# A change to a kernel

A Trainium2 kernel in raw Bass. Each change is traced through the code before it is run; then its result is given, and at the end why.

## The inputs

From the reference program:

~~~python
D_MODEL = 1024
BATCH = 1
SEQ = 256
DEPTH = 1
DEC_BATCH = 8
DEC_SEQ = 8
PAST_LEN = 1024
PAGE_SIZE = 128
HEAD_DIM = 64
A_Q_HEADS = D_MODEL // HEAD_DIM
A_KV_HEADS = A_Q_HEADS // 4
A_GROUP = A_Q_HEADS // A_KV_HEADS
WINDOW = 128
R_HEADS = 8
R_DK = D_MODEL // (2 * R_HEADS)
R_DV = D_MODEL // R_HEADS
R_CHUNK = 128
ROPE_BASE = 10000.0
C_CHUNK = 128
C_GROUPS = 8
C_GROUP_WIDTH = D_MODEL // C_GROUPS
N_EXPERTS = 32
TOP_K = 4
D_FF = D_MODEL
SWIGLU_LIMIT = 7.0
SWIGLU_ALPHA = 1.702
MOE_BLOCK = 128
EPS = 1e-6
IN_SPLITS = (A_Q_HEADS * HEAD_DIM, A_KV_HEADS * HEAD_DIM, A_KV_HEADS * HEAD_DIM,
             R_HEADS * R_DK, R_HEADS * R_DK, R_HEADS * R_DV, R_HEADS * R_DV,
             D_MODEL, D_MODEL, 3 * D_MODEL)
kernel_name = 'hybrid_swa_retention_gmlp_moe_step'
_drawn_inputs = setup_inputs
def setup_inputs(seed: int = 0) -> dict:
    key = jax.random.key(seed)
    ks = iter(jax.random.split(key, 40))
    def nrm(shape, scale):
        return jax.random.normal(next(ks), shape, jnp.float32) * scale
    D = D_MODEL
    w_buf = min(WINDOW, PAST_LEN)
    d_in = sum(IN_SPLITS)
    return {
        'x_prompt': nrm((BATCH, SEQ, D), 1.0),
        'x_sample': nrm((DEC_BATCH, DEC_SEQ, D), 1.0),
        'c_prompt': nrm((BATCH, D), 1.0),
        'c_sample': nrm((DEC_BATCH, D), 1.0),
        'cache_attn_k': nrm((DEPTH, DEC_BATCH, w_buf, A_KV_HEADS, HEAD_DIM), 1.0),
        'cache_attn_v': nrm((DEPTH, DEC_BATCH, w_buf, A_KV_HEADS, HEAD_DIM), 1.0),
        'state_retention': nrm((DEPTH, DEC_BATCH, R_HEADS, R_DK, R_DV), 0.5),
        'ln_mix_g': 1.0 + nrm((DEPTH, D), 0.02),
        'ln_ffn_g': 1.0 + nrm((DEPTH, D), 0.02),
        'w_ada': nrm((DEPTH, D, 6 * D), 0.5 * D ** -0.5),
        'b_ada': nrm((DEPTH, 6 * D), 0.02),
        'w_in': nrm((DEPTH, D, d_in), D ** -0.5),
        'b_gate': nrm((DEPTH, 3 * D), 0.1),
        'q_norm_g': 1.0 + nrm((DEPTH, HEAD_DIM), 0.02),
        'k_norm_g': 1.0 + nrm((DEPTH, HEAD_DIM), 0.02),
        'attn_sinks': nrm((DEPTH, A_Q_HEADS), 0.5),
        'ret_norm_g': 1.0 + nrm((DEPTH, D), 0.02),
        'gm_ln_g': 1.0 + nrm((DEPTH, D), 0.02),
        'gm_ln_b': nrm((DEPTH, D), 0.02),
        'gm_ws': nrm((DEPTH, C_GROUPS, C_CHUNK, C_CHUNK), C_CHUNK ** -0.5),
        'gm_bs': 1.0 + nrm((DEPTH, C_GROUPS, C_CHUNK), 0.02),
        'w_out': nrm((DEPTH, D, D), D ** -0.5),
        'router_w': nrm((DEPTH, D, N_EXPERTS), D ** -0.5),
        'router_b': nrm((DEPTH, N_EXPERTS), 0.01),
        'moe_w1': nrm((DEPTH, N_EXPERTS, D, 2 * D_FF), D ** -0.5),
        'moe_b1': nrm((DEPTH, N_EXPERTS, 2 * D_FF), 0.01),
        'moe_w2': nrm((DEPTH, N_EXPERTS, D_FF, D), D_FF ** -0.5),
        'moe_b2': nrm((DEPTH, N_EXPERTS, D), 0.01),
    }
def setup_inputs(seed=0):
    import zlib
    import numpy as np
    out = dict(_drawn_inputs(seed))
    spreads = {}
    factors = {'cache_attn_k': 2.859,
     'ln_ffn_g': 3.441,
     'b_gate': 4.664,
     'q_norm_g': 21.714,
     'k_norm_g': 8.02,
     'attn_sinks': 200.0,
     'ret_norm_g': 7.629,
     'gm_ln_g': 24.006,
     'gm_ln_b': 24.16,
     'gm_bs': 8.0,
     'router_b': 7.165,
     'moe_b1': 8.0,
     'moe_b2': 64.0}
    for name, (base, spread) in spreads.items():
        noise = np.random.default_rng([zlib.crc32(name.encode()), seed]).standard_normal(out[name].shape)
        drawn = base * np.exp(spread * noise) if base else spread * noise
        out[name] = jnp.asarray(drawn.astype(out[name].dtype))
    for name, factor in factors.items():
        out[name] = (out[name] * factor).astype(out[name].dtype)
    return out
~~~

## The kernel

This version passes the check below. Parts that the changes do not touch are left out, as marked.

~~~python
import numpy as np
import concourse.bass as bass
from concourse import mybir
from concourse.alu_op_type import AluOpType as ALU
ACT = mybir.ActivationFunctionType
AX = mybir.AxisListType
FP32 = mybir.dt.float32
I32 = mybir.dt.int32
U32 = mybir.dt.uint32
P = 128
D = 1024
KD = D // P
HALF = 512
BATCH_S, STEPS = 8, 8
SEQ = 256
TOKENS = SEQ + BATCH_S * STEPS
ROWS = [P, P, TOKENS - 2 * P]
# ... lines 18 to 21 left out
NEXP, TOPK = 32, 4
# ... lines 23 to 29 left out
ADA_UNITS, IN_UNITS, OUT_UNITS = 12, 19, 2
DENSE_UNITS = ADA_UNITS + IN_UNITS + OUT_UNITS
AQ0, AQ1, AKV, CU0, CU1, CV0, CV1, RQ, RK, RV0, RV1, GA0, GA1, GC0, GC1, RG0, RG1, GB0, GB1 = range(IN_UNITS)
# ... lines 33 to 41 left out
BLOCK = 64
# ... lines 43 to 53 left out
PARAM_WIDTHS = [("k_gain", 256), ("sinks", 16), ("sink_rows", 1), ("q_gain", 1), ("router_b", 32),
                ("mix_bias", 8), ("mix_bias_s", 8)]
PARAM_AT = {}
PARAM_COLS = 0
# ... lines 58 to 64 stand in the diff
AUX += ["ada4", "ada5", "kT0", "kT1", "kT2"]
for _t in range(2):
    AUX += [f"qT{_t}{q}" for q in range(4)]
    for _g in range(KVH):
        AUX += [f"sc{_t}{_g}{k}" for k in range(_t + 1)]
        AUX += [f"ada{6 + 4 * _t + _g}"] if 4 * _t + _g < 6 else []
# ... lines 71 to 76 left out
for _t in range(2):
    for _h in range(2):
        AUX += [f"rqT{_t}{_h}", f"rkT{_t}{_h}", f"ra{_t}{_h}", f"ro{_t}{_h}"]
    AUX += [f"rs{_t}{_h}" for _h in range(2)]
AUX += ["rqT2", "rkT2", "ra2", "ro2"]
for _b in range(BATCH_S):
    AUX += [f"ri{_b}", f"rs2{_b}0", f"rs2{_b}1"]
# ... lines 84 to 91 stand in the diff
    with ExitStack() as ctx:
        build(nc, ctx, ins, outs)
def build(nc, ctx, ins, outs):
    def sb(name, shape, dt=FP32):
        return ctx.enter_context(nc.sbuf_tensor(name, shape, dt))
    def sem(name):
        return ctx.enter_context(nc.semaphore(name))
    ring = sb("ring", [P, SLOTS, 4096])
    xT = sb("xT", [P, KD, TOKENS])
    R = sb("R", [P, 3, D])
    T = sb("T", [P, 3, D])
    U = sb("U", [P, 3, D])
    V = sb("V", [P, 3, D])
    W = sb("W", [P, 3, D])
    spare = ring[:, DENSE_SLOTS:SLOTS, :].rearrange("p s c -> p (s c)")
    XQK, XV, XC, XG = (spare[:, n * 3 * D:(n + 1) * 3 * D].rearrange("p (t d) -> p t d", t=3) for n in range(4))
# ... lines 108 to 115 left out
    ps = ctx.enter_context(nc.psum_tensor("ps", [P, 8, HALF], FP32))
# ... lines 117 to 129 left out
    def cut(at, *shape):
        size = int(np.prod(shape))
        assert at + size <= ARENA, (at, size)
        v = arena[:, at:at + size]
        if len(shape) == 2:
            v = v.rearrange("p (a b) -> p a b", a=shape[0])
        if len(shape) == 3:
            v = v.rearrange("p (a b c) -> p a b c", a=shape[0], b=shape[1])
        return v
# ... lines 139 to 167 left out
    gate_e = cut(352, 3, NEXP)
    slot_of = cut(448, 3, NEXP)
# ... lines 170 to 174 left out
    pick = cut(832, 3, BLOCK)
    pick_gate = cut(1024, 3, 2, BLOCK)
    sel_now = cut(1408, 2, 3)
    xgT = cut(1536, 4, 2, BLOCK)
    actT = cut(2048, 4, 2, BLOCK)
    gateT = cut(2560, 3 * P)
    y_blk = cut(2944, HALF)
    g_cut = cut(3456, HALF)
    g_act = cut(3968, HALF)
    u_cut = cut(4480, HALF)
    h_act = cut(4992, HALF)
    b1_rows = W[:, 0, :]
    passed = cut(3456, 2, NEXP)
    hot = cut(3456, 3, TOPK * NEXP)
    hot_gate = cut(3968, 3, TOPK * NEXP)
    top = cut(4480, 3, 8)
    top_at = cut(4512, 3, 8)
# ... lines 192 to 200 stand in the diff
        "c_in", "x_in", "consts_in", "params_in", "mod_bias_in", "ln_mix_in"))
    gm_in, gate_bias_in, ret_gain_in, ln_ffn_in, x_again_in, router_in, b2_in = map(sem, (
        "gm_in", "gate_bias_in", "ret_gain_in", "ln_ffn_in", "x_again_in", "router_in", "b2_in"))
    state_in = [sem(f"state_in{i}") for i in range(2)]
    cache_in = [sem(f"cache_in{i}") for i in range(2)]
    b1_in = [sem(f"b1_in{i}") for i in range(2)]
    stored, kv_stored, gmlp_stored, retention_stored, stat_clean, ga_used, gmlp_merged, scaled, merged = map(sem, ("stored", "kv_stored", "gmlp_stored", "retention_stored", "stat_clean", "ga_used", "gmlp_merged", "scaled", "merged"))
    silu_done, squared, mean_sq, sqrt_done, select_in = map(sem, (
        "silu_done", "squared", "mean_sq", "sqrt_done", "select_in"))
    tr_ready, xT_ready, z_ready, z_used, gates_ready, diag_ready = map(sem, (
        "tr_ready", "xT_ready", "z_ready", "z_used", "gates_ready", "diag_ready"))
    aux_ready = sem("aux_ready")
    aux_used = [sem(f"aux_used{i}") for i in range(AUX_BANKS)]
    dve_step, pool_step, act_step = sem("dve_step"), sem("pool_step"), sem("act_step")
    var_ready, cv_ready, mixw_ready, gmlp_done, gate_biased, gate_ready = map(sem, (
# ... lines 216 to 222 stand in the diff
        "x1_ready", "top_ready", "top_exp", "routed", "table_ready", "moe_init"))
    (picked, gates_picked, gathered, xg_ready, g_ready, g_cut_ready, g_act_ready, u_ready, act_ready, actT_done,
     actT_ready, gateT_done, gateT_ready, y_done, y_ready, added, final_ready, moe_step) = map(sem, (
        "picked", "gates_picked", "gathered", "xg_ready", "g_ready", "g_cut_ready", "g_act_ready", "u_ready",
        "act_ready", "actT_done", "actT_ready", "gateT_done", "gateT_ready", "y_done", "y_ready", "added",
        "final_ready", "moe_step"))
    scattered, xg_rows, turned = sem("scattered"), sem("xg_rows"), sem("turned")
    block = ctx.enter_context(nc.Block())
    def aux_bank(name):
        return ps[:, AUX_FIRST + AUX_AT[name] % AUX_BANKS, :]
    def aux_filled(eng, name):
        eng.wait_ge(aux_ready, AUX_AT[name] + 1)
    def aux_taken(eng, name):
        n = AUX_AT[name]
        eng.wait_ge(aux_used[n % AUX_BANKS], n // AUX_BANKS + 1)
    def used(name):
        return aux_used[AUX_AT[name] % AUX_BANKS]
    def unit_arrived(eng, u):
        eng.wait_ge(unit_in[u % DENSE_SLOTS], 16 * (u // DENSE_SLOTS + 1))
    def unit_consumed(eng, u):
        kind, n = DENSE_ORDER[u]
        if kind == "ada":
            eng.wait_ge(aux_ready, AUX_AT[f"ada{n}"] + 1)
        else:
            eng.wait_ge(z_ready, 3 * (n + 1))
    def z_banks(idx):
# ... lines 249 to 255 stand in the diff
    def _(sp):
        def load_unit(u):
            if u >= DENSE_SLOTS:
                unit_consumed(sp, u - DENSE_SLOTS)
            sp.dma_start(ring[:, u % DENSE_SLOTS, :], ins["w_dense"][u, :, :]).then_inc(unit_in[u % DENSE_SLOTS], 16)
        sp.dma_start(silu_c, ins["c"]).then_inc(c_in, 16)
        load_unit(0)
        for j in range(4):
            sp.dma_start(mod_bias[32 * j:32 * j + 32], ins["b_ada"][j].partition_broadcast(32)).then_inc(mod_bias_in, 16)
        load_unit(1)
        sp.dma_start(R[:, 0:2, :], ins["x_prompt"].rearrange("(t p) d -> p t d", p=P)).then_inc(x_in, 16)
        sp.dma_start(R[0:64, 2, :], ins["x_sample"]).then_inc(x_in, 16)
        sp.dma_start(consts[:, 0:FIRST_CONSTS], ins["consts"][:, 0:FIRST_CONSTS]).then_inc(select_in, 16)
        sp.dma_start(ln_gain, ins["ln_mix_g"].partition_broadcast(P)).then_inc(ln_mix_in, 16)
# ... lines 270 to 272 left out
        sp.dma_start(consts[:, FIRST_CONSTS:], ins["consts"][:, FIRST_CONSTS:]).then_inc(consts_in, 16)
        for u in range(5, DENSE_UNITS):
            load_unit(u)
        for j in (0, 3, 4, 5, 1, 2):
            if j < DENSE_SLOTS:
                unit_consumed(sp, DENSE_UNITS - DENSE_SLOTS + j)
            elif j == DENSE_SLOTS:
                sp.wait_ge(merged, 3)
            sp.dma_start(ring[:, j, :], ins["w_moe"][0, j, :, :]).then_inc(unit_in[j], 16)
        sp.wait_ge(table_ready, 1)
        for n in range(2):
            sp.dma_start(W[0:1, n, :], ins["b1"][0:1, n, :]).then_inc(b1_in[n], 16)
        with sp.Fori(1, NEXP) as e:
            before = sp.value_load(table_i[0:1, bass.ds(MAX_BLOCKS + 1 + e, 1)], min_val=1, max_val=MAX_BLOCKS)
            for j in range(EXPERT_UNITS):
                sp.wait_ge(unit_used, EXPERT_UNITS * before + j)
                sp.dma_start(ring[:, j, :], ins["w_moe"][bass.ds(e, 1), j, :, :].rearrange("a p n -> p (a n)")).then_inc(unit_in[j], 16)
                if j in (1, 3):
                    sp.dma_start(W[0:1, j // 2, :], ins["b1"][bass.ds(e, 1), j // 2, :]).then_inc(b1_in[j // 2], 16)
# ... lines 292 to 297 left out
        sp.wait_ge(retention_stored, 16)
        sp.wait_ge(state_stored, 16 * BATCH_S)
    @block.gpsimd
    def _(pool):
# ... lines 302 to 324 left out
        def add_gate_bias(buf, half, chunk, n):
            pool.wait_ge(gate_bias_in, 16 * n)
            pool.wait_ge(z_used, 4 * (chunk + 1))
            for t, r in enumerate(ROWS):
                v = buf[0:r, t, HALF * half:HALF * half + HALF]
                nc.gpsimd.tensor_tensor(v, v, gate_bias[0:r], ALU.add).then_inc(gate_biased, 1)
            pool.wait_ge(gate_biased, 3 * n)
        def load_state(b):
            pool.dma_start(V[0:64, b % 2, :].rearrange("p (h e) -> p h e", h=RH),
                           ins["state"][b].rearrange("h d e -> d h e")).then_inc(state_in[b % 2], 16)
# ... lines 335 to 341 left out
        nc.gpsimd.tensor_tensor(mixT, mixT, const("causal").unsqueeze(1).to_broadcast([P, GG, 128]), ALU.mult).then_inc(mixw_ready, 1)
        nc.gpsimd.tensor_tensor(mixT_s[0:64], mixT_s[0:64], const("blockcausal")[0:64].unsqueeze(1).to_broadcast([64, GG, 64]), ALU.mult).then_inc(mixw_ready, 1)
        pool.wait_ge(z_used, 4 * (GA1 + 1))
        for t, r in enumerate(ROWS):
            nc.gpsimd.tensor_tensor(XG[0:r, t, :], XG[0:r, t, :], gate_bias_a[0:r], ALU.add).then_inc(gate_biased, 1)
        pool.wait_ge(cv_ready, 3)
        pool.dma_start(outs["sample_gmlp_v"], XC[0:64, 2, :]).then_inc(gmlp_stored, 16)
# ... lines 349 to 353 left out
        pool.dma_start(ret_gain, ins["ret_norm_g"].partition_broadcast(P)).then_inc(ret_gain_in, 16)
        for b in range(BATCH_S):
# ... lines 356 to 363 left out
            if b >= 1:
                pool.wait_ge(new_state, 2 * b)
                pool.dma_start(outs["sample_retention"][b - 1].rearrange("h d e -> d h e"),
                               V[0:64, 2, :].rearrange("p (h e) -> p h e", h=RH)).then_inc(state_stored, 16)
            if b == 2:
                pool.wait_ge(z_used, 4 * (RG1 + 1))
                pool.wait_ge(ret_gain_in, 16)
                for t, r in enumerate(ROWS):
                    nc.gpsimd.tensor_tensor(XG[0:r, t, :], XG[0:r, t, :], ret_gain[0:r], ALU.mult).then_inc(silu_scaled, 1)
# ... lines 373 to 379 stand in the diff
        pool.dma_start(outs["prompt_retention"].rearrange("h d e -> d h e"), state[0:64]).then_inc(retention_stored, 16)
        pool.dma_start(ln_ffn, ins["ln_ffn_g"].partition_broadcast(P)).then_inc(ln_ffn_in, 16)
        pool.wait_ge(gmlp_merged, 3)
        pool.dma_start(R[:, 0:2, :], ins["x_prompt"].rearrange("(t p) d -> p t d", p=P)).then_inc(x_again_in, 16)
# ... lines 384 to 399 stand in the diff
        into = {AQ0: (R, 0, ACT.Copy), AQ1: (R, HALF, ACT.Copy), AKV: (V, 0, ACT.Copy),
                CU0: (W, 0, ACT.Gelu_apprx_tanh), CU1: (W, HALF, ACT.Gelu_apprx_tanh),
                CV0: (XC, 0, ACT.Gelu_apprx_tanh), CV1: (XC, HALF, ACT.Gelu_apprx_tanh),
                RQ: (XQK, 0, ACT.Copy), RK: (XQK, HALF, ACT.Copy), RV0: (XV, 0, ACT.Copy), RV1: (XV, HALF, ACT.Copy),
                GA0: (XG, 0, ACT.Copy), GA1: (XG, HALF, ACT.Copy), GC0: (R, 0, ACT.Copy), GC1: (R, HALF, ACT.Copy),
                RG0: (XG, 0, ACT.Silu), RG1: (XG, HALF, ACT.Silu), GB0: (XC, 0, ACT.Copy), GB1: (XC, HALF, ACT.Copy),
                IN_UNITS: (W, 0, ACT.Copy), IN_UNITS + 1: (W, HALF, ACT.Copy)}
        z_pieces = iter(range(3 * (IN_UNITS + OUT_UNITS)))
        def take_pieces(count):
            for _ in range(count):
                n = next(z_pieces)
                idx, t = divmod(n, 3)
                buf, c0, func = into[idx]
                if n == 3 * RG0:
                    act.wait_ge(ga_used, 3)
                if n == 3 * GB0:
                    act.wait_ge(gmlp_stored, 16)
                for src, tile, c, w in z_banks(idx):
                    if tile == t:
                        act.wait_ge(z_ready, n + 1)
                        A(buf[0:ROWS[t], t, c0 + c:c0 + c + w], src, func).then_inc(z_used, 1)
        def gate(buf, biased, per_tile):
            for t, r in enumerate(ROWS):
                act.wait_ge(gate_biased, biased + t + 1)
                A(buf[0:r, t, :], buf[0:r, t, :], ACT.Sigmoid).then_inc(gate_ready, 1)
        act.wait_ge(c_in, 16)
        A(silu_c, silu_c, ACT.Silu).then_inc(silu_done, 1)
        act.wait_ge(x_in, 32)
        act.wait_ge(stat_clean, 1)
        for t in (2, 0, 1):
            A(W[0:ROWS[t], t, :], R[0:ROWS[t], t, :], ACT.Square, accum_out=stat[0:ROWS[t], t:t + 1]).then_inc(squared, 1)
# ... lines 431 to 438 left out
        def take_kT(t):
            name = f"kT{t}"
            aux_filled(act, name)
            A(kTa[0:64, :, t * P:t * P + ROWS[t]], aux_bank(name)[0:64, 0:4 * ROWS[t]].rearrange("p (h m) -> p h m", h=4), ACT.Copy).then_inc(used(name), 1)
# ... lines 443 to 464 left out
        for t in range(2):
            take_qT(t)
            for g in range(KVH):
                softmax(4, P * (t + 1))
                take_pieces(2)
                for k in range(t + 1):
                    name = f"pT{t}{g}{k}"
                    aux_filled(act, name)
                    A(pT[:, k, :], aux_bank(name), ACT.Copy).then_inc(used(name), 1)
        take_qT(2)
        for b in range(BATCH_S):
# ... lines 476 to 480 left out
            A(pT[:, 0, 0:P], aux_bank(name)[:, 0:P], ACT.Copy).then_inc(used(name), 1)
            name = f"pv2{b}"
            aux_filled(act, name)
            A(oT[0:64, :, b * STEPS:(b + 1) * STEPS], aux_bank(name)[0:64, 0:P].rearrange("p (h t) -> p h t", h=QH), ACT.Copy).then_inc(used(name), 1)
        for h in range(2):
            name = f"oback{h}"
            aux_filled(act, name)
            A(T[0:64, 2, HALF * h:HALF * h + HALF], aux_bank(name)[0:64], ACT.Copy).then_inc(used(name), 1)
# ... lines 489 to 491 left out
        for t in range(2):
            for h in range(2):
                for src, dst in (("rqT", rqT), ("rkT", rkT)):
                    name = f"{src}{t}{h}"
                    aux_filled(act, name)
                    A(dst[0:64, 4 * h:4 * h + 4, :], aux_bank(name)[0:64].rearrange("p (h m) -> p h m", h=4), ACT.Copy).then_inc(used(name), 1)
# ... lines 498 to 500 left out
                A(U[:, t, HALF * h:HALF * h + HALF], aux_bank(name), ACT.Copy).then_inc(used(name), 1)
        for name, dst in (("rqT2", rqT), ("rkT2", rkT)):
            aux_filled(act, name)
            A(dst[0:64, :, 0:64], aux_bank(name)[0:64].rearrange("p (h m) -> p h m", h=8), ACT.Copy).then_inc(used(name), 1)
        take_pieces(2)
        aux_filled(act, "ro2")
        A(ro_s, aux_bank("ro2"), ACT.Copy).then_inc(used("ro2"), 1)
        gate(R, 6, 1)
        def square_heads(t):
            act.wait_ge(head_centred, t + 1)
            if t:
                act.wait_ge(mean_sq, 8 + t)
            A(squares[0:ROWS[t]], U[0:ROWS[t], t, :], ACT.Square).then_inc(head_squared, 1)
            sqrt_of(stat[:, 16:24], 9 + t)
        for b in range(BATCH_S):
# ... lines 516 to 554 stand in the diff
        def take_turned(i):
            act.wait_ge(turned, i)
# ... lines 557 to 565 stand in the diff
            A(g_act, g_cut, ACT.Gelu_apprx_sigmoid).then_inc(g_act_ready, 1)
            take_gathered(i + 1)
            act.wait_ge(actT_done, i)
            A(actT, ps[:, 4, :].rearrange("p (c a s) -> p c a s", c=4, a=2), ACT.Copy).then_inc(actT_ready, 1)
            act.wait_ge(gateT_done, i)
            act.wait_ge(scattered, 3 * i)
            A(gateT[:, 0:TOKENS], ps[:, 5, 0:TOKENS], ACT.Copy).then_inc(gateT_ready, 1)
            take_turned(i + 1)
            act.wait_ge(unit_used, EXPERT_UNITS * i + 5)
            A(y_blk, ps[:, 2, :], ACT.Copy).then_inc(y_ready, 1)
    @block.vector
    def _(dve):
        X = nc.vector
        counts = {}
        def done(ins, signal=dve_step):
            counts[signal.name] = counts.get(signal.name, 0) + 1
            ins.then_inc(signal, 1)
            dve.wait_ge(signal, counts[signal.name])
        def rows(v, r, *shape):
            return v[0:r].to_broadcast([r, *shape])
        done(X.memset(stat[:, :], 1.0), stat_clean)
        def add_ada_bias(n):
            name = f"ada{n}"
            aux_filled(dve, name)
            X.tensor_tensor(mod[:, n, :], aux_bank(name)[:, 0:128], mod_bias[:, n // 4, 128 * (n % 4):128 * (n % 4) + 128], ALU.add).then_inc(used(name), 1)
# ... lines 591 to 594 left out
        def scale_gain(gain, n):
            for s, (out, r) in gains.items():
                for h in range(2):
                    name = f"gain{n}{s}{h}"
                    cols = slice(HALF * h, HALF * h + HALF)
                    aux_filled(dve, name)
                    X.scalar_tensor_tensor(out=out[:, cols], in0=aux_bank(name)[0:r], scalar=1.0, in1=gain[0:r, cols],
                                           op0=ALU.add, op1=ALU.mult).then_inc(used(name), 1)
# ... lines 603 to 609 left out
        def shift(n):
            for x, tiles in (("s0", (2,)), ("s1", (2,)), ("p0", (0, 1)), ("p1", (0, 1))):
                name = f"shift{n}{x}"
                cols = slice(HALF * int(x[1]), HALF * int(x[1]) + HALF)
                aux_filled(dve, name)
                for t in tiles:
                    r = ROWS[t]
                    ins = X.tensor_tensor(T[0:r, t, cols], W[0:r, t, cols], aux_bank(name)[0:r], ALU.add)
# ... lines 618 to 768 left out
        X.tensor_tensor(ra[0:64, 0, :].rearrange("p (h m) -> p h m", h=8), aux_bank("ra2")[0:64].rearrange("p (h m) -> p h m", h=8),
                        const("blockcausal")[0:64].unsqueeze(1).to_broadcast([64, 8, 64]), ALU.mult).then_inc(used("ra2"), 1)
# ... lines 771 to 782 left out
        def merge_gmlp(t):
            r = ROWS[t]
            dve.wait_ge(gate_ready, 3 + t + 1)
# ... lines 786 to 792 left out
        for b in range(BATCH_S):
            if b:
                dve.wait_ge(state_stored, 16 * b)
# ... lines 796 to 798 left out
            X.tensor_tensor(mine, aux_bank(name)[:, 0:64].rearrange("p (h t) -> p h t", h=RH), mine, ALU.add).then_inc(used(name), 1)
            for h in range(2):
# ... lines 801 to 804 left out
                X.tensor_tensor(new, aux_bank(name)[0:64], st, ALU.add).then_inc(used(name), 1)
                aux_taken(dve, name)
                n4 = new.rearrange("p (h e) -> p h e", h=4)
                done(X.tensor_tensor(n4, n4, const("chunk_decay")[0:64, 8 + 4 * h:12 + 4 * h].unsqueeze(2).to_broadcast([64, 4, RDV]), ALU.mult), new_state)
            if b in (1, 3):
                aux_taken(dve, f"ro{b // 2}0")
                aux_taken(dve, f"ro{b // 2}1")
                head_norm(b // 2)
            if b in (0, 2, 4):
# ... lines 814 to 827 stand in the diff
        dve.wait_ge(ln_ffn_in, 16)
        scale_gain(ln_ffn, 1)
        for h in range(2):
            cols = slice(HALF * h, HALF * h + HALF)
            for t, r in enumerate(ROWS):
# ... lines 833 to 837 left out
        normalise()
        shift(1)
        for x in HALVES:
            aux_taken(dve, f"shift1{x}")
# ... lines 842 to 850 stand in the diff
            X.tensor_tensor(logits[0:r, t, :], aux_bank(name)[0:r, 0:NEXP], param("router_b")[0:r], ALU.add).then_inc(used(name), 1)
        for t in range(3):
            aux_taken(dve, f"lg{t}")
            done(X.max(top[:, t, :], logits[:, t, :]))
        done(X.tensor_tensor(top_gate, top[:, :, 0:TOPK], top[:, :, 0:1].to_broadcast([P, 3, TOPK]), ALU.subtract), top_ready)
        for t in range(3):
            done(X.max_index(top_i[:, t, :], top[:, t, :], logits[:, t, :]))
        done(X.tensor_copy(top_at, top_i[:, :, :]))
        choices = [P, 3, TOPK, NEXP]
        hot4 = hot.rearrange("p t (k e) -> p t k e", k=TOPK)
        hot_gate4 = hot_gate.rearrange("p t (k e) -> p t k e", k=TOPK)
# ... lines 862 to 873 stand in the diff
        aux_taken(dve, "cnt")
        done(X.tensor_scalar(n_of, counted, float(BLOCK), 1.0, ALU.is_gt, ALU.add))
        for m in range(2, TOKENS // BLOCK):
            done(X.scalar_tensor_tensor(out=n_of, in0=counted, scalar=float(BLOCK * m), in1=n_of, op0=ALU.is_gt, op1=ALU.add))
        done(X.tensor_tensor_scan(out=cum_of, data0=ones[:, 0:NEXP], data1=n_of, initial=0.0, op0=ALU.mult, op1=ALU.add))
# ... lines 879 to 883 left out
        done(X.tensor_tensor(table_rows, ident[:, 0:MAX_BLOCKS].unsqueeze(1).to_broadcast([P, 2, MAX_BLOCKS]),
                             of_block.unsqueeze(2).to_broadcast([P, 2, MAX_BLOCKS]), ALU.mult), diag_ready)
        for t, r in enumerate(ROWS):
            name = f"pos{t}"
            aux_filled(dve, name)
            s = slot_of[0:r, t, :]
# ... lines 890 to 895 stand in the diff
        X.tensor_copy(table_i[0:1, 0:MAX_BLOCKS], table[0:1, 0, :]).then_inc(used("table"), 1)
# ... lines 897 to 910 stand in the diff
            dve.wait_ge(unit_used, EXPERT_UNITS * i - 1)
            X.tensor_tensor(pick_gate, pick.unsqueeze(2).to_broadcast([P, 3, 2, BLOCK]),
                            sel_now[:, 1, :].unsqueeze(2).unsqueeze(3).to_broadcast([P, 3, 2, BLOCK]), ALU.mult).then_inc(gates_picked, 1)
# ... lines 914 to 920 stand in the diff
            X.tensor_scalar(u_cut, ps[:, 1, :], LIMIT, -LIMIT, ALU.min, ALU.max).then_inc(dve_step, 1)
            dve.wait_ge(dve_step, i + counts["dve_step"])
            dve.wait_ge(g_act_ready, i)
            X.scalar_tensor_tensor(out=h_act, in0=u_cut, scalar=1.0, in1=g_act, op0=ALU.add, op1=ALU.mult).then_inc(act_ready, 1)
            for t, r in enumerate(ROWS):
                dve.wait_ge(scattered, 3 * i + t - 2)
                both = U[0:r, t, :].rearrange("p (a b) -> p a b", a=2)
                X.tensor_tensor(both, ps[0:r, 6:8, :], both, ALU.add).then_inc(added, 1)
        for t, r in enumerate(ROWS):
            dve.wait_ge(scattered, 3 * n_blocks + t + 1)
            both = U[0:r, t, :].rearrange("p (a b) -> p a b", a=2)
            X.tensor_tensor(both, ps[0:r, 6:8, :], both, ALU.add).then_inc(added, 1)
            dve.wait_ge(added, 3 * n_blocks + t + 2)
            X.tensor_tensor(U[0:r, t, :], U[0:r, t, :], V[0:r, 2 if t == 2 else 0, :], ALU.mult).then_inc(scaled, 1)
            dve.wait_ge(scaled, t + 1)
            X.tensor_tensor(R[0:r, t, :], R[0:r, t, :], U[0:r, t, :], ALU.add).then_inc(final_ready, 1)
    @block.tensor
    def _(pe):
        mm = nc.tensor.matmul
        def tr(out, in_, r, **kw):
            return nc.tensor.transpose(out, in_, ident[0:r, 0:r], **kw)
        def aux_free(name):
            n = AUX_AT[name]
            if n >= AUX_BANKS:
                pe.wait_ge(aux_used[n % AUX_BANKS], n // AUX_BANKS)
        def modulation(n):
# ... lines 947 to 954 left out
            last.then_inc(aux_ready, 1)
        def spread(n, bank, cols, r):
            for j in range(4):
                last = mm(bank[0:r, 128 * j:128 * j + 128], select[:, j, cols:cols + r], mod[:, n, :], start=True, stop=True)
            return last
        def spread_halves(kind, first, halves):
            for x in halves:
                name = f"{kind}{x}"
                aux_free(name)
                cols, r = (P, 64) if x[0] == "s" else (0, P)
                spread(first + int(x[1]), aux_bank(name), cols, r).then_inc(aux_ready, 1)
        def shifted(n):
            def ready(t, k0):
# ... lines 968 to 980 stand in the diff
                idx, t = divmod(next(z_pieces), 3)
                u = proj_unit(idx)
                wv = ring[:, u % DENSE_SLOTS, :].rearrange("p (k c) -> p k c", k=KD)
                banks = z_banks(idx)
                if t == 0:
                    unit_arrived(pe, u)
                    if idx >= 2:
                        pe.wait_ge(z_used, 4 * (idx - 1))
                if t < 2:
                    for k in range(KD):
                        last = mm(banks[t][0], xT[:, k, t * P:t * P + P], wv[:, k, :], start=(k == 0), stop=(k == KD - 1))
                else:
                    if idx >= 1:
                        pe.wait_ge(z_used, 4 * idx)
                    for k in range(KD):
                        for a in range(2):
                            last = mm(banks[2 + a][0], xT[:, k, 2 * P:TOKENS], wv[:, k, 256 * a:256 * a + 256],
# ... lines 998 to 1007 stand in the diff
        transpose_all(T, TR_NORM, shifted(0), 0)
        pe.wait_ge(xT_ready, 5)
        project(9)
# ... lines 1011 to 1013 left out
        for t, r in enumerate(ROWS):
# ... lines 1015 to 1019 left out
            last.then_inc(aux_ready, 1)
        def transpose_queries(t):
            n, r = (2, 64) if t == 2 else (4, P)
            for q in range(n):
# ... lines 1024 to 1028 left out
                last.then_inc(aux_ready, 1)
# ... lines 1030 to 1034 left out
        for t in range(2):
            transpose_queries(t)
            for g in range(KVH):
                for k in range(t + 1):
# ... lines 1039 to 1044 left out
                    last.then_inc(aux_ready, 1)
# ... lines 1046 to 1111 left out
        for t in range(2):
# ... lines 1113 to 1141 left out
            for h in range(2):
# ... lines 1143 to 1148 left out
                last.then_inc(aux_ready, 1)
        for name, c0 in (("rqT2", 0), ("rkT2", HALF)):
# ... lines 1151 to 1153 left out
            last.then_inc(aux_ready, 1)
# ... lines 1155 to 1160 left out
        last.then_inc(aux_ready, 1)
# ... lines 1162 to 1166 left out
        last.then_inc(aux_ready, 1)
        for b in range(BATCH_S):
# ... lines 1169 to 1174 left out
            last.then_inc(aux_ready, 1)
            pe.wait_ge(kd_ready, b + 1)
            for h in range(2):
# ... lines 1178 to 1183 left out
                last.then_inc(aux_ready, 1)
            project(SAMPLE_PIECES[b])
        aux_taken(pe, f"ri{BATCH_S - 1}")
        for h in range(2):
            name = f"rback{h}"
            aux_free(name)
            for n in range(4):
# ... lines 1191 to 1202 stand in the diff
        pe.wait_ge(router_in, 16)
        for t, r in enumerate(ROWS):
            name = f"lg{t}"
            aux_free(name)
# ... lines 1207 to 1213 stand in the diff
            last = mm(aux_bank("cnt")[:, 0:NEXP], ones[0:r, :], select_e[0:r, s, :], start=(s == 0), stop=(s == 2))
        last.then_inc(aux_ready, 1)
        for t, r in enumerate(ROWS):
            name = f"pos{t}"
            aux_free(name)
            for s in range(t + 1):
# ... lines 1220 to 1243 stand in the diff
                for a in range(2):
                    last = mm(ps[64 * a:64 * a + 64, 3, :], pick[0:r, t, :], T[0:r, t, HALF * a:HALF * a + HALF],
                              start=(t == 0), stop=(t == 2), skip_group_check=True)
            last.then_inc(gathered, 1)
# ... lines 1248 to 1252 left out
        def scatter(n, t):
            pe.wait_ge(added, 3 * n + t - 2)
            for a in range(2):
                last = mm(ps[:, 6 + a, :], gateT[64 * a:64 * a + 64, t * P:(t + 1) * P], y_blk[64 * a:64 * a + 64, :], start=True, stop=True)
# ... lines 1257 to 1265 stand in the diff
            e = pe.value_load(table_i[0:1, bass.ds(i - 1, 1)], min_val=0, max_val=NEXP - 1)
            pe.wait_ge(xg_ready, i)
            for half in range(2):
                for j in (2 * half, 2 * half + 1):
# ... lines 1270 to 1283 left out
            pe.wait_ge(gateT_ready, i)
# ... lines 1285 to 1390 left out
def kernel(**inputs):
# ... lines 1392 to 1395 left out
    ins = {name: nc.dram_tensor("in_" + name, a.shape, mybir.dt.from_np(a.dtype), kind="ExternalInput").ap() for name, a in arrays.items()}
# ... lines 1397 to 1406 left out
~~~

## The check

Each version is built for the chip and then run in the instruction-level simulator with its race detector on. The run must end, and the outputs must be finite and agree with the reference within bounds. A version can fail by a data race, a semaphore race, a deadlock, NaN or inf, wrong values, a read of memory that it has not written, or a refusal by the build. The simulator fills memory that was never written with NaN and refuses most reads of bytes that still belong to an earlier tile.

## Change 1, to the kernel above

~~~diff
--- before.py
+++ after.py
@@ -58,7 +58,7 @@
 for _name, _width in PARAM_WIDTHS:
     PARAM_AT[_name] = (PARAM_COLS, PARAM_COLS + _width)
     PARAM_COLS += _width
-SAMPLE_PIECES = [2, 1, 1, 1, 1, 1, 1, 0]
+SAMPLE_PIECES = [2, 2, 1, 1, 1, 1, 0, 0]
 AUX_FIRST, AUX_BANKS = 5, 3
 HALVES = ["s0", "s1", "p0", "p1"]
 AUX = ["ada2", "ada3"] + [f"gain0{x}" for x in HALVES] + ["ada0", "ada1"] + [f"shift0{x}" for x in HALVES]
@@ -84,8 +84,7 @@
 AUX += ["rback0", "rback1"]
 AUX += [f"g1{s}{h}" for s in "ps" for h in range(2)]
 AUX += [f"gain1{x}" for x in HALVES] + [f"shift1{x}" for x in HALVES]
-AUX += ["lg0", "lg1", "lg2"] + [f"g2{s}{h}" for s in "ps" for h in range(2)]
-AUX += ["cnt", "pos0", "pos1", "pos2", "gT", "b2a0", "b2a1", "b2b0", "b2b1", "b2c0", "b2c1", "table"]
+AUX += ["lg0", "lg1", "lg2", "cnt", "pos0", "pos1", "pos2", "table", "gT"]
 AUX_AT = {name: n for n, name in enumerate(AUX)}
 def hybrid_step_kernel(nc, ins, outs):
     from contextlib import ExitStack
@@ -192,9 +191,7 @@
     top_gate = cut(4544, 3, TOPK)
     top_sum = cut(4560, 3)
     table_rows = cut(4608, 2, MAX_BLOCKS)
-    b2_sb = W[:, 2, :]
     xg_s = W[:, 2, 0:HALF]
-    gates_T = xT[0:NEXP, 0, :]
     unit_in = [sem(f"unit_in{s}") for s in range(SLOTS)]
     unit_used = sem("unit_used")
     c_in, x_in, consts_in, params_in, mod_bias_in, ln_mix_in = map(sem, (
@@ -216,7 +213,8 @@
         "var_ready", "cv_ready", "mixw_ready", "gmlp_done", "gate_biased", "gate_ready"))
     roped, scores_masked, state_ready, kd_ready, inter_added, head_centred, head_squared, silu_scaled, new_state = map(sem, (
         "roped", "scores_masked", "state_ready", "kd_ready", "inter_added", "head_centred", "head_squared", "silu_scaled", "new_state"))
-    state_stored = sem("state_stored")
+    state_stored, gate2_ready, gate2_taken, y_clean, sum_clean = map(sem, (
+        "state_stored", "gate2_ready", "gate2_taken", "y_clean", "sum_clean"))
     ret_scaled, qk_normed, max_ready, exp_done, probs_ready, v_free = map(sem, (
         "ret_scaled", "qk_normed", "max_ready", "exp_done", "probs_ready", "v_free"))
     x1_ready, top_ready, top_exp, routed, table_ready, moe_init = map(sem, (
@@ -249,7 +247,7 @@
         s = idx % 2
         return [(ps[:, s, :], 0, 0, HALF), (ps[:, 2 + s, :], 1, 0, HALF),
                 (ps[0:64, 4, 0:256], 2, 0, 256), (ps[64:128, 4, 0:256], 2, 256, 256)]
-    TR_BANKS = [4, 0, 1, 2, 3]
+    TR_BANKS = [4, 0, 1, 3, 2]
     TR_NORM = [(2, 0, 8), (0, 0, 4), (1, 0, 4), (0, 4, 4), (1, 4, 4)]
     TR_MERGED = [(0, 0, 4), (0, 4, 4), (1, 0, 4), (1, 4, 4), (2, 0, 8)]
     @block.sync
@@ -373,7 +371,8 @@
             if b == 5:
                 add_gate_bias(XC, 0, GB0, 4)
                 load_gate_bias(1, 1)
-        add_gate_bias(XC, 1, GB1, 5)
+            if b == 6:
+                add_gate_bias(XC, 1, GB1, 5)
         pool.wait_ge(new_state, 2 * BATCH_S)
         pool.dma_start(outs["sample_retention"][BATCH_S - 1].rearrange("h d e -> d h e"),
                        V[0:64, 2, :].rearrange("p (h e) -> p h e", h=RH)).then_inc(state_stored, 16)
@@ -384,16 +383,22 @@
         pool.dma_start(R[0:64, 2, :], ins["x_sample"]).then_inc(x_again_in, 16)
         pool.wait_ge(merged, 3)
         pool.dma_start(router_w, ins["router_w"]).then_inc(router_in, 16)
+        pool.wait_ge(retention_stored, 16)
+        nc.gpsimd.memset(y_blk, 0.0).then_inc(y_clean, 1)
+        pool.wait_ge(y_clean, 1)
+        for a in range(2):
+            pool.dma_start(y_blk[64 * a:64 * a + NEXP], ins["b2"][:, HALF * a:HALF * a + HALF]).then_inc(b2_in, 16)
         aux_taken(pool, "shift1p1")
-        pool.dma_start(b2_sb[0:NEXP], ins["b2"]).then_inc(b2_in, 16)
+        nc.gpsimd.memset(U[:, :, :], 0.0).then_inc(sum_clean, 1)
     @block.scalar
     def _(act):
         A = nc.scalar.activation
         def sqrt_of(cols, n, r=P):
             act.wait_ge(mean_sq, n)
             A(cols, cols, ACT.Sqrt).then_inc(sqrt_done, 1)
-        def take_transposed(n, parts):
-            for q, (t, k0, nk) in enumerate(parts):
+        def take_transposed(n, parts, first=0, last=5):
+            for q in range(first, last):
+                t, k0, nk = parts[q]
                 act.wait_ge(tr_ready, 5 * n + q + 1)
                 r = ROWS[t]
                 A(xT[:, k0:k0 + nk, t * P:t * P + r], ps[:, TR_BANKS[q], :].rearrange("p (k m) -> p k m", m=r), ACT.Copy).then_inc(xT_ready, 1)
@@ -516,39 +521,32 @@
             take_pieces(SAMPLE_PIECES[b])
             if b in (1, 3):
                 square_heads(b // 2)
+        gate(XC, 12, 1)
         for h in range(2):
             name = f"rback{h}"
             aux_filled(act, name)
             A(U[0:64, 2, HALF * h:HALF * h + HALF], aux_bank(name)[0:64], ACT.Copy).then_inc(used(name), 1)
         square_heads(2)
-        gate(XC, 12, 1)
-        take_transposed(1, TR_MERGED)
+        take_transposed(1, TR_MERGED, 0, 4)
         act.wait_ge(state_stored, 16 * BATCH_S)
         for s, rows, t in (("p", P, 0), ("s", 64, 2)):
             for h in range(2):
                 name = f"g1{s}{h}"
                 aux_filled(act, name)
                 A(V[0:rows, t, HALF * h:HALF * h + HALF], aux_bank(name)[0:rows], ACT.Copy).then_inc(used(name), 1)
-        for t, pieces in enumerate((5, 1, 0)):
+        take_pieces(2)
+        take_transposed(1, TR_MERGED, 4)
+        for t, pieces in enumerate((3, 1, 0)):
             take_pieces(pieces)
             act.wait_ge(x1_ready, t + 1)
             A(W[0:ROWS[t], t, :], R[0:ROWS[t], t, :], ACT.Square, accum_out=stat[0:ROWS[t], t:t + 1]).then_inc(squared, 1)
         sqrt_of(stat[:, 0:3], 12)
         take_transposed(2, TR_NORM)
-        for s, rows, t in (("p", P, 0), ("s", 64, 2)):
-            for h in range(2):
-                name = f"g2{s}{h}"
-                aux_filled(act, name)
-                A(V[0:rows, t, HALF * h:HALF * h + HALF], aux_bank(name)[0:rows], ACT.Copy).then_inc(used(name), 1)
         act.wait_ge(top_ready, 1)
         A(top_gate, top_gate, ACT.Exp).then_inc(top_exp, 1)
-        aux_filled(act, "gT")
-        A(gates_T[:, 0:TOKENS], aux_bank("gT")[0:NEXP, 0:TOKENS], ACT.Copy).then_inc(used("gT"), 1)
-        for t, r in enumerate(ROWS):
-            for h in range(2):
-                name = f"b2{'abc'[t]}{h}"
-                aux_filled(act, name)
-                A(U[0:r, t, HALF * h:HALF * h + HALF], aux_bank(name)[0:r], ACT.Copy).then_inc(used(name), 1)
+        for bank, (rows, t) in enumerate(((P, 0), (P, 0), (64, 2), (64, 2))):
+            act.wait_ge(gate2_ready, bank + 1)
+            A(V[0:rows, t, HALF * (bank % 2):HALF * (bank % 2) + HALF], ps[0:rows, bank, :], ACT.Copy).then_inc(gate2_taken, 1)
         def take_gathered(i):
             act.wait_ge(gathered, i)
             A(xg_s, ps[:, 3, :], ACT.Copy).then_inc(xg_rows, 1)
@@ -557,9 +555,12 @@
             A(xgT, ps[:, 3, :].rearrange("p (c a s) -> p c a s", c=4, a=2), ACT.Copy).then_inc(xg_ready, 1)
         take_gathered(1)
         take_turned(1)
-        act.wait_ge(moe_init, 1)
+        aux_filled(act, "gT")
+        A(gateT[:, 0:TOKENS], aux_bank("gT")[:, 0:TOKENS], ACT.Copy).then_inc(used("gT"), 1)
+        aux_taken(act, "gT")
+        act.sem_inc(gateT_ready, 1)
+        act.wait_ge(b2_in, 32)
         act.sem_inc(y_ready, 1)
-        act.sem_inc(gateT_ready, 1)
         n_blocks = act.value_load(table_i[0:1, MAX_BLOCKS:MAX_BLOCKS + 1], min_val=NEXP, max_val=MAX_BLOCKS - 1)
         with act.Fori(1, n_blocks + 1) as i:
             act.wait_ge(g_cut_ready, i)
@@ -814,14 +815,18 @@
                 merge_gmlp(b // 2)
             if b in (5, 6):
                 silu_times(b - 5)
+        def merge_retention(t):
+            r = ROWS[t]
+            dve.wait_ge(gate_ready, 6 + t + 1)
+            done(X.tensor_tensor(U[0:r, t, :], U[0:r, t, :], XC[0:r, t, :], ALU.mult))
+            done(X.tensor_tensor(T[0:r, t, :], T[0:r, t, :], U[0:r, t, :], ALU.add), merged)
+        merge_retention(0)
+        merge_retention(1)
         aux_taken(dve, "rback0")
         aux_taken(dve, "rback1")
         head_norm(2)
         silu_times(2)
-        for t, r in enumerate(ROWS):
-            dve.wait_ge(gate_ready, 6 + t + 1)
-            done(X.tensor_tensor(U[0:r, t, :], U[0:r, t, :], XC[0:r, t, :], ALU.mult))
-            done(X.tensor_tensor(T[0:r, t, :], T[0:r, t, :], U[0:r, t, :], ALU.add), merged)
+        merge_retention(2)
         dve.wait_ge(x_again_in, 32)
         for name in ("g1p0", "g1p1", "g1s0", "g1s1"):
             aux_taken(dve, name)
@@ -842,9 +847,13 @@
         dve.wait_ge(retention_stored, 16)
         dve.wait_ge(params_in, 16)
         iota = const("iota")
+        def pick_slots():
+            X.tensor_tensor(pick, iota.unsqueeze(1).to_broadcast([P, 3, BLOCK]), sel_now[:, 0, :].unsqueeze(2).to_broadcast([P, 3, BLOCK]), ALU.is_equal).then_inc(picked, 1)
         logits = rtmp
         done(X.memset(logits, 0.0))
         done(X.memset(slot_of, -1.0))
+        done(X.memset(pick_gate, 0.0))
+        done(X.memset(gateT, 0.0), added)
         for t, r in enumerate(ROWS):
             name = f"lg{t}"
             aux_filled(dve, name)
@@ -862,12 +871,6 @@
         done(X.tensor_tensor(hot4, iota[:, 0:NEXP].unsqueeze(1).unsqueeze(1).to_broadcast(choices),
                              top_at[:, :, 0:TOPK].unsqueeze(3).to_broadcast(choices), ALU.is_equal))
         done(X.tensor_reduce(select_e, hot.rearrange("p t (k e) -> p t e k", k=TOPK), AX.X, ALU.add), routed)
-        dve.wait_ge(top_exp, 1)
-        done(X.tensor_reduce(top_sum, top_gate, AX.X, ALU.add))
-        done(X.reciprocal(top_sum, top_sum))
-        done(X.tensor_tensor(top_gate, top_gate, top_sum.unsqueeze(2).to_broadcast([P, 3, TOPK]), ALU.mult))
-        done(X.tensor_tensor(hot_gate4, hot4, top_gate.unsqueeze(3).to_broadcast(choices), ALU.mult))
-        done(X.tensor_reduce(gate_e, hot_gate.rearrange("p t (k e) -> p t e k", k=TOPK), AX.X, ALU.add), gates_ready)
         aux_filled(dve, "cnt")
         counted = rtmp[:, 1, :]
         X.tensor_copy(counted, aux_bank("cnt")[:, 0:NEXP]).then_inc(used("cnt"), 1)
@@ -890,6 +893,8 @@
             X.scalar_tensor_tensor(out=s, in0=aux_bank(name)[0:r, 0:NEXP], scalar=1.0, in1=select_e[0:r, t, :], op0=ALU.add, op1=ALU.mult).then_inc(used(name), 1)
             aux_taken(dve, name)
             done(X.tensor_scalar(s, s, 1.0, None, ALU.subtract))
+        done(X.tensor_copy(sel_now[:, 0, :], slot_of[:, :, 0]))
+        pick_slots()
         aux_filled(dve, "table")
         table = aux_bank("table")[:, 0:2 * MAX_BLOCKS].rearrange("p (a g) -> p a g", a=2)
         done(X.tensor_copy(slot_base, table[:, 1, :]))
@@ -897,14 +902,20 @@
         aux_taken(dve, "table")
         done(X.tensor_copy(table_i[0:1, MAX_BLOCKS:MAX_BLOCKS + 1], cum_of[0:1, NEXP - 1:NEXP]))
         done(X.tensor_tensor(table_i[0:1, MAX_BLOCKS + 1:MAX_BLOCKS + 1 + NEXP], cum_of[0:1, :], n_of[0:1, :], ALU.subtract), table_ready)
-        done(X.memset(y_blk, 0.0), added)
-        done(X.memset(gateT, 0.0), moe_init)
+        dve.wait_ge(top_exp, 1)
+        done(X.tensor_reduce(top_sum, top_gate, AX.X, ALU.add))
+        done(X.reciprocal(top_sum, top_sum))
+        done(X.tensor_tensor(top_gate, top_gate, top_sum.unsqueeze(2).to_broadcast([P, 3, TOPK]), ALU.mult))
+        done(X.tensor_tensor(hot_gate4, hot4, top_gate.unsqueeze(3).to_broadcast(choices), ALU.mult))
+        done(X.tensor_reduce(gate_e, hot_gate.rearrange("p t (k e) -> p t e k", k=TOPK), AX.X, ALU.add))
+        done(X.tensor_copy(pick_gate[:, :, :, 0:NEXP], gate_e.unsqueeze(2).to_broadcast([P, 3, 2, NEXP])), gates_ready)
+        done(X.tensor_copy(sel_now[:, 1, :], gate_e[:, :, 0]))
         def pick_tokens(at, e, waited):
             X.tensor_scalar(sel_now[:, 0, :], slot_of[:, :, bass.ds(e, 1)].rearrange("p t a -> p (t a)"), slot_base[:, bass.ds(at, 1)], None, ALU.subtract).then_inc(moe_step, 1)
             X.tensor_copy(sel_now[:, 1, :], gate_e[:, :, bass.ds(e, 1)].rearrange("p t a -> p (t a)")).then_inc(moe_step, 1)
             dve.wait_ge(moe_step, waited)
-            X.tensor_tensor(pick, iota.unsqueeze(1).to_broadcast([P, 3, BLOCK]), sel_now[:, 0, :].unsqueeze(2).to_broadcast([P, 3, BLOCK]), ALU.is_equal).then_inc(picked, 1)
-        pick_tokens(0, 0, 2)
+            pick_slots()
+        dve.wait_ge(sum_clean, 1)
         n_blocks = dve.value_load(table_i[0:1, MAX_BLOCKS:MAX_BLOCKS + 1], min_val=NEXP, max_val=MAX_BLOCKS - 1)
         with dve.Fori(1, n_blocks + 1) as i:
             dve.wait_ge(picked, i)
@@ -914,7 +925,7 @@
             e_next = dve.value_load(table_i[0:1, bass.ds(i, 1)], min_val=0, max_val=NEXP - 1)
             dve.wait_ge(gates_picked, i)
             dve.wait_ge(gathered, i)
-            pick_tokens(i, e_next, 2 * i + 2)
+            pick_tokens(i, e_next, 2 * i)
             dve.wait_ge(unit_used, EXPERT_UNITS * i + 1)
             X.tensor_scalar(g_cut, ps[:, 0, :], LIMIT, None, ALU.min).then_inc(g_cut_ready, 1)
             dve.wait_ge(unit_used, EXPERT_UNITS * i + 3)
@@ -968,13 +979,14 @@
                 for x in (("s0", "s1") if t == 2 else (f"p{k0 // 4}",)):
                     aux_taken(pe, f"shift{n}{x}")
             return ready
-        def transpose_all(buf, parts, ready, n):
-            for q, (t, k0, nk) in enumerate(parts):
+        def transpose_all(buf, parts, ready, n, first=0, last=5):
+            for q in range(first, last):
+                t, k0, nk = parts[q]
                 ready(t, k0)
                 r = ROWS[t]
                 for k in range(nk):
-                    last = tr(ps[:, TR_BANKS[q], k * r:k * r + r], buf[0:r, t, (k0 + k) * P:(k0 + k + 1) * P], r)
-                last.then_inc(tr_ready, 1)
+                    tr_last = tr(ps[:, TR_BANKS[q], k * r:k * r + r], buf[0:r, t, (k0 + k) * P:(k0 + k + 1) * P], r)
+                tr_last.then_inc(tr_ready, 1)
         z_pieces = iter(range(3 * (IN_UNITS + OUT_UNITS)))
         def project(count):
             for _ in range(count):
@@ -998,10 +1010,10 @@
                                       start=(k == 0), stop=(k == KD - 1), skip_group_check=True)
                 last.then_inc(z_ready, 1)
         pe.wait_ge(silu_done, 1)
-        pe.wait_ge(select_in, 16)
         for kind, chunks in (("gain0", (2, 3)), ("shift0", (0, 1))):
             for n in chunks:
                 modulation(n)
+            pe.wait_ge(select_in, 16)
             for n in chunks:
                 aux_taken(pe, f"ada{n}")
             spread_halves(kind, chunks[0], HALVES)
@@ -1191,12 +1203,16 @@
                 hh = 4 * h + n
                 last = tr(aux_bank(name)[0:64, n * P:n * P + P], ro_s[:, hh * 64:hh * 64 + 64], P)
             last.then_inc(aux_ready, 1)
-        transpose_all(T, TR_MERGED, lambda t, k0: pe.wait_ge(merged, t + 1), 1)
-        pe.wait_ge(xT_ready, 10)
+        merged_tile = lambda t, k0: pe.wait_ge(merged, t + 1)
+        transpose_all(T, TR_MERGED, merged_tile, 1, 0, 4)
         spread_halves("g1", 4, ("p0", "p1", "s0", "s1"))
+        pe.wait_ge(xT_ready, 9)
+        project(2)
+        transpose_all(T, TR_MERGED, merged_tile, 1, 4)
         spread_halves("gain1", 8, HALVES)
         spread_halves("shift1", 6, HALVES[0:3])
-        project(6)
+        pe.wait_ge(xT_ready, 10)
+        project(4)
         spread_halves("shift1", 6, HALVES[3:])
         transpose_all(T, TR_NORM, shifted(1), 2)
         pe.wait_ge(xT_ready, 15)
@@ -1207,7 +1223,8 @@
             for k in range(KD):
                 last = mm(aux_bank(name)[0:r, 0:NEXP], xT[:, k, t * P:t * P + r], router_w[:, k, :], start=(k == 0), stop=(k == KD - 1))
             last.then_inc(aux_ready, 1)
-        spread_halves("g2", 10, ("p0", "p1", "s0", "s1"))
+        for bank, (cols, r) in enumerate(((0, P), (0, P), (P, 64), (P, 64))):
+            spread(10 + bank % 2, ps[:, bank, :], cols, r).then_inc(gate2_ready, 1)
         pe.wait_ge(routed, 1)
         aux_free("cnt")
         for s, r in enumerate(ROWS):
@@ -1220,24 +1237,10 @@
                 w = const("before") if s == t else ones
                 last = mm(aux_bank(name)[0:r, 0:NEXP], w[0:ROWS[s], 0:r], select_e[0:ROWS[s], s, :], start=(s == 0), stop=(s == t))
             last.then_inc(aux_ready, 1)
-        pe.wait_ge(gates_ready, 1)
-        aux_free("gT")
-        for t, r in enumerate(ROWS):
-            last = tr(aux_bank("gT")[0:NEXP, t * P:t * P + r], gate_e[0:r, t, :], r)
-        last.then_inc(aux_ready, 1)
-        aux_taken(pe, "gT")
-        pe.wait_ge(b2_in, 16)
-        for t, r in enumerate(ROWS):
-            for h in range(2):
-                name = f"b2{'abc'[t]}{h}"
-                aux_free(name)
-                mm(aux_bank(name)[0:r], gates_T[:, t * P:t * P + r], b2_sb[0:NEXP, HALF * h:HALF * h + HALF], start=True, stop=True).then_inc(aux_ready, 1)
         pe.wait_ge(diag_ready, 1)
         aux_free("table")
         mm(aux_bank("table")[:, 0:2 * MAX_BLOCKS], ones[0:MAX_BLOCKS, :], table_rows[0:MAX_BLOCKS].rearrange("p a g -> p (a g)"),
            start=True, stop=True).then_inc(aux_ready, 1)
-        for name in AUX[-3:]:
-            aux_taken(pe, name)
         def gather(n):
             pe.wait_ge(picked, n)
             for t, r in enumerate(ROWS):
@@ -1257,9 +1260,16 @@
             last.then_inc(scattered, 1)
         def filled(j):
             return DENSE_UNITS // DENSE_SLOTS if j < DENSE_SLOTS else 0
-        pe.wait_ge(moe_init, 1)
         gather(1)
         turn(1)
+        pe.wait_ge(gates_ready, 1)
+        aux_free("gT")
+        for t, r in enumerate(ROWS):
+            last = tr(aux_bank("gT")[:, t * P:t * P + r], pick_gate[0:r, t, :, :], r)
+        last.then_inc(aux_ready, 1)
+        pe.wait_ge(gate2_taken, 4)
+        for name in ("pos2", "table", "gT"):
+            aux_taken(pe, name)
         pe.sem_inc(unit_used, EXPERT_UNITS - 1)
         n_blocks = pe.value_load(table_i[0:1, MAX_BLOCKS:MAX_BLOCKS + 1], min_val=NEXP, max_val=MAX_BLOCKS - 1)
         with pe.Fori(1, n_blocks + 1) as i:
~~~

### Trace

1. Hunks in order.
 - `SAMPLE_PIECES` is redistributed. `AUX` loses `g2*` and `b2*`, and `table` now precedes `gT`.
 - `b2_sb` and `gates_T` go. New semaphores: `gate2_ready`, `gate2_taken`, `y_clean`, `sum_clean`.
 - `TR_BANKS` swaps its last two banks.
 - Pool moves the GB1 bias to b == 6, clears `y_blk`, loads b2 into it and clears `U`.
 - ACT moves the XC gate earlier, splits the merged transposes, copies gate2 from banks 0..3 and makes the first `gateT` from `gT`.
 - DVE merges tiles 0 and 1 early, picks early, and moves the `top_exp` chain after the pick and table.
 - PE moves the `select_in` wait, splits the transposes and the out-projection, spreads gate2 into banks 0..3, and places `gather(1)`, `turn(1)`, then `gT`.

2. Piece counts. The old sum is 2+6+0 = 8 and the new one is 2+2+1+1+1+1 = 8, with the last piece at b = 5. Pool's `add_gate_bias(XC, 1, GB1, 5)` at b == 6 waits for `z_used` 4*(GB1+1), which ACT supplies in its own b = 5 trip. `new_state` 12 also comes from b = 5, so no cycle forms. The gate waits of 13, 14 and 15 match the three increments after 12.

3. Merging. `merge_retention(0)` and `(1)` follow `silu_times` at b = 5 and 6 on the same queue. ACT runs the gate before the `rback` copies, and nothing the gate waits on needs `rback`. `merged` still counts tiles 0, 1, 2 in order.

4. Merged transposes. Parts 0..3 use banks 4, 0, 1, 3, and part 4 uses bank 2. `project(2)` handles piece index 19 (s = 1) for tiles 0 and 1, in banks 1 and 3. Were those banks emptied? `pe.wait_ge(xT_ready, 9)` covers both copies. Part 4 then fills bank 2, whose last owner, index 18 tile 1, was read before the bias and merge. After `xT_ready` 10, `project(4)` uses bank 4, then 0, 2, 4, with waits of 76 and 80 on `z_used`. ACT takes 2+3+1 = 6 pieces, matching PE's 2+4. W tiles 0 and 1 are now written with only `merged` 2 guaranteed. Whether `head_norm(2)` touches W is in left-out lines.

5. Aux waits. `g1s1` needs `g1p0` taken, and ACT takes that after parts 0..3, which PE has already issued. `gain1p1` needs `gain1s0`, which DVE takes in `scale_gain` before it needs any output piece. This is live.

6. Initial scatter. `pick_gate` is zeroed, then columns 0..31 of each half receive `gate_e`. The `gT` transpose gives 128 partitions, with expert e at 64a+e. `y_blk[64 * a:64 * a + NEXP]` holds half a of b2. The first scatter therefore puts the b2 term into banks 6 and 7, and `U` starts at zero. Clearing `y_blk` before its DMAs is closed by `y_clean`, and both DMAs by `b2_in` 32. `U` reaches DVE through `sum_clean`. The `gateT` memset supplies the single `added` increment that the y_blk memset gave before, and it reaches ACT through `gates_ready` and the PE transpose. `moe_step` now gains two per trip, so `2 * i` fits.

7. Does DVE overwrite `pick_gate` while the `gT` transpose reads it? Its first write in the loop waits for `unit_used`, which PE raises only after waiting for `gT`. That holds. Aux banks 5..7 are released by the same three waits on `pos2`, `table` and `gT`.

8. Gate2 in banks 0..3. PE writes them after `xT_ready` 15, so the transposes have been copied out. Bank 3 takes `(P, 64)` and half 1, and the fourth increment of `gate2_ready` follows. ACT then runs:
 `A(V[0:rows, t, ...], ps[0:rows, bank, :], ACT.Copy).then_inc(gate2_taken, 1)`
 For bank = 3 it reads `ps[0:64, 3, :]`. Who writes bank 3 next? `gather(1)` does, through `mm(ps[64 * a:64 * a + 64, 3, :], pick...)`, and for a = 0 those are the same partitions.

9. Is that write held behind ACT's read? `pe.wait_ge(gate2_taken, 4)` stands after `gather(1)`, `turn(1)` and the `gT` transposes, too late for the gather. Inside `gather` the only wait is `pe.wait_ge(picked, n)`, with n = 1.

10. Could `picked` 1 imply ACT's copy? DVE raises it in `pick_slots()`, following the slot arithmetic. Before that it waits for `cnt` and `pos0..2`, which PE fills and DVE releases. The old `dve.wait_ge(top_exp, 1)` that stood ahead is now after the pick. Even `top_exp` would cover only the Exp, which ACT issues before the gate2 copies. PE's intervening waits are `routed` and `diag_ready` (DVE) and aux slots from `lg0` on, whose users are DVE. Pool contributes nothing here. Lines 879 to 883 are left out, but they sit in DVE's count arithmetic and nothing printed suggests an ACT wait there.

11. So ACT's bank 3 read and PE's first gather are unordered. `turn(1)` is different: it follows ACT's `xg_s` copy, which follows the gate2 copies on ACT's queue. ACT's `act.wait_ge(gathered, 1)` orders only ACT's later read behind PE. DVE has many operations before the pick, so ACT may usually finish first, but time is not an order. The Trainium skill's PSUM page says engines touching one bank and quadrant together raise a collision, and that access must be guarded by semaphore per bank. An early gather would also put token rows into the sample's gate in V.

12. Remaining places. `select_in` moves past `modulation`; those lines are partly left out, while `spread`, the visible reader of `select`, still follows the wait. Final V reads are ordered by `gate2_taken`, then PE's `unit_used`, then DVE. Moving `sem_inc(gateT_ready, 1)` after `aux_taken(act, "gT")` makes it follow the completed copy. `sel_now[:, 1, :]` is written with `done` before the loop reads it.

13. Weighing. Counts, banks and the b2 rewrite close, and no cycle appears. The unclosed place is bank 3, between ACT's fourth gate2 copy and PE's `gather(1)`. A detector that goes by semaphore order should report it on any schedule; one that sees only overlap in time might not, because the DVE path is long. The forecast is a data race on PSUM bank 3.

Verdict before the run: it fails with a data race (chance of passing: 17 in 100).

### Result

The version failed with a data race.

~~~text
PsumBankConflict: PSUM bank conflict (core 0): PE WRITE(ps) and the earlier Activation READ(ps) both use PSUM bank 3, partitions 0-31, and nothing orders them: the earlier instruction is Activation instruction #263 and engine PE is only synchronized with Activation instructions through #258.
Prior Instruction I-853 : ACT Activation wait:S[gate2_ready]>=4 out=[dt.float32@V_set+2560:[[3072, 64], [1, 512]]] in=[dt.float32@ps_set+1536:[[4096, 64], [1, 512]], 0, 1, 0] func=ActivationFunctionType.Copy  update:S[gate2_taken]++1
Current Instruction I-4310 :  PE Matmult wait:S[picked]>=1 out=[dt.float32@ps_set+1536:[[4096, 64], [1, 512]]] in=[dt.float32@T_set:[[3072, 128], [1, 512]], dt.float32@arena_set+832:[[5888, 128], [1, 64]]] start_tensor_calc=True stop_tensor_calc=False tile_size=(128, 64) tile_position=(0, 0) 
~~~

## Trying a fix

Steps 8 to 11 found this: Activation #263 is the copy waiting for `gate2_ready` 4, while PE's Matmult in `gather(1)` waits only for `picked` 1 and knows Activation through #258. The `gate2_taken` wait must precede that first write to bank 3.

~~~diff
--- before.py
+++ after.py
@@ -1261,4 +1261,5 @@
         def filled(j):
             return DENSE_UNITS // DENSE_SLOTS if j < DENSE_SLOTS else 0
+        pe.wait_ge(gate2_taken, 4)
         gather(1)
         turn(1)
@@ -1268,5 +1269,4 @@
             last = tr(aux_bank("gT")[:, t * P:t * P + r], pick_gate[0:r, t, :, :], r)
         last.then_inc(aux_ready, 1)
-        pe.wait_ge(gate2_taken, 4)
         for name in ("pos2", "table", "gT"):
             aux_taken(pe, name)
~~~

Four `gate2_taken` increments mean all four ACT copies have completed, so the gather may write bank 3, and the loop may write banks 0 to 2. ACT needs only `top_ready` and the PE spreads for those copies; both come before the moved wait in their queues, so no cycle forms. No count changes. What remains is a second fault hidden behind the first, most likely in the early pick, the arena or the b2 seeding, where some lines are left out. Chance of passing: 83 in 100.

The patched version gave wrong values.

~~~text
output 0 (1, 256, 1024): relative error 8.392e-01 (under 2e-2 is asked for); farthest at (0, 78, 577): 57.492740631103516 for 9.928587913513184
output 1 (8, 8, 1024): relative error 1.049e-05 (under 2e-2 is asked for); farthest at (7, 0, 626): -8.755406379699707 for -8.755071640014648
output 2 (1, 1, 128, 4, 64): relative error 1.746e-06 (under 2e-2 is asked for); farthest at (0, 0, 109, 3, 23): -21.374652862548828 for -21.374788284301758
output 3 (1, 1, 128, 4, 64): relative error 2.172e-06 (under 2e-2 is asked for); farthest at (0, 0, 50, 1, 38): -3.6860392093658447 for -3.686062812805176
output 4 (1, 1, 8, 64, 128): relative error 3.329e-06 (under 2e-2 is asked for); farthest at (0, 0, 6, 1, 125): 0.753109335899353 for 0.75318843126297
output 5 (1, 8, 8, 4, 64): relative error 1.487e-06 (under 2e-2 is asked for); farthest at (0, 2, 3, 1, 17): -17.779605865478516 for -17.779727935791016
[cut]
~~~

### A second try, on top of the first

The bank 3 conflict is gone, and wrong values that it hid now show. Output 0, farthest at token 78, is wrong by 8.392e-01; output 1, the sample, agrees. `passed = cut(3456, 2, NEXP)` covers 3456 to 3519; `hot = cut(3456, 3, TOPK * NEXP)` begins there too, so the overlap is tile 0's choices 0 and 1. The left-out block arithmetic after the scan likely writes `passed`. The change moved the `top_exp` chain below it, so `hot_gate4` multiplies overwritten `hot4`, giving tile 0 wrong gates, in DVE queue order and without a race. A repair must keep `hot` whole until that product. Placing `passed` at 3968 shares it with `hot_gate`, now written only afterwards, and keeps the early pick. No other printed temporary of the chain overlaps.

~~~diff
--- before.py
+++ after.py
@@ -184,5 +184,5 @@
     h_act = cut(4992, HALF)
     b1_rows = W[:, 0, :]
-    passed = cut(3456, 2, NEXP)
+    passed = cut(3968, 2, NEXP)
     hot = cut(3456, 3, TOPK * NEXP)
     hot_gate = cut(3968, 3, TOPK * NEXP)
~~~

`hot` holds 3456 to 3839 and stays whole. `passed` takes 3968 to 4031, last needed for the block table, before `hot_gate` is written there; `g_act` uses the place only in the loop. No wait or count changes. The risk is a left-out tile placed at 3968, or a left-out line that does not write `passed` as supposed. Token 78 in tile 0 and a correct sample fit the overlap closely, which outweighs that risk. Chance of passing: 92 in 100.

The patched version passed the check.

The pass confirms both patches together; they were not run on a chip. The first try said that `top_ready` comes before the moved wait in its queue, but that wait is in PE's queue and `top_ready` in DVE's: DVE raises it before `routed`, for which PE waits earlier, so no cycle forms. The first patched run had shown the bank conflict gone; the move of `passed` was not run alone, and its cause and free place rest partly on left-out lines. Both cure their faults. The earlier wait gives up overlap of `gather(1)` with ACT's copies; the early pick stays. No other printed place needs mending.

## Why change 1 failed

Two rules decide the case. Two engines on one PSUM bank and quadrant need an ordering semaphore, by the message and the PSUM page. In the earlier passing kernel gate2 went through the aux banks, whose `aux_free` and `aux_used` counts ordered each reuse, so no ACT copy of it read bank 3.

The second is about the arena: tiles cut over the same columns share bytes, so every read of what one holds must come before the other is written. Before the change `hot_gate4` had been computed before the counting work, which likely writes `passed`. DVE's own waits keep either order free of a race, so only the values could show the loss.

The PSUM page reports a hardware error and wrong data when such bank accesses overlap, and an earlier matmul would put token rows into the gate. A chip is therefore exposed to the first fault, though whether timing hits it was not run. The second does not depend on timing, so a chip would compute the same wrong gates.

The trace in hindsight. Steps 8 to 10 decided the first fault: bank 3, the late `gate2_taken` wait, and a `picked` that implies no gate2 copy. The result settles step 13's doubt about the detector: it reports the pair by missing order.

Step 13 was too narrow where it names bank 3 as the one unclosed place and lets the b2 rewrite close, since the b2 seed and every later block take their gates from `gate_e`. Step 1 saw the `top_exp` chain move, but no step asked what is written over `hot` in between. Step 10 looked at lines 879 to 883 only for an ACT wait, not for what they write. Its reading of those lines, and step 11's of `turn(1)` following the `xg_s` copy, rested on left-out lines.

The `W` remark in step 4 stayed open. The patched version passed without any change to `W`.

To carry over. When a copy is moved from rotating PSUM banks to fixed ones, check that the first write to that bank by another engine is ordered after the copy, by a wait on the copy's semaphore or by a chain of waits; a wait that stands only before the loop is too late for a write ahead of it. When a computation is moved later, check that nothing it now passes writes over the columns that it still reads.
